# A change to a kernel

A Trainium2 kernel in Tile. Each change is traced through the code before it is run; then its result is given, and at the end why.

## The inputs

From the reference program:

~~~python
D_MODEL = 1024
BATCH = 1
SEQ = 1024
DEPTH = 1
DEC_BATCH = 8
DEC_SEQ = 4
PAST_LEN = 2048
PAGE_SIZE = 128
HEAD_DIM = 64
MIX_WIDTH = D_MODEL
ATT_WIDTH = MIX_WIDTH // 2
CONV_DIM = MIX_WIDTH - ATT_WIDTH
N_Q_HEADS = ATT_WIDTH // HEAD_DIM
N_KV_HEADS = 2
GQA_GROUP = N_Q_HEADS // N_KV_HEADS
CONV_GROUPS = CONV_DIM // HEAD_DIM
CONV_WIDTH = 3
WINDOW = 128
BLOCK = 128
N_BUCKETS = 32
MAX_DISTANCE = 128
D_FF = 2816
D_PLE = 256
RMS_EPS = 1e-6
IN_COLS = ATT_WIDTH + 2 * N_KV_HEADS * HEAD_DIM + 3 * CONV_DIM
NEG_INF = -1e30
kernel_name = "hybrid_swa_shortconv_macaron_decoder_step"
_drawn_inputs = setup_inputs
def setup_inputs(seed: int = 0) -> dict:
    key = jax.random.key(seed)
    ks = jax.random.split(key, 32)
    f32 = jnp.float32
    def nrm(k, shape, scale):
        return jax.random.normal(k, shape, f32) * scale
    def gain(k, shape):
        return 1.0 + 0.05 * jax.random.normal(k, shape, f32)
    win = min(WINDOW, PAST_LEN)
    D = D_MODEL
    return {
        "x_prompt": nrm(ks[0], (BATCH, SEQ, D), 1.0),
        "x_sample": nrm(ks[1], (DEC_BATCH, DEC_SEQ, D), 1.0),
        "p_prompt": nrm(ks[2], (DEPTH, BATCH, SEQ, D_PLE), 1.0),
        "p_sample": nrm(ks[3], (DEPTH, DEC_BATCH, DEC_SEQ, D_PLE), 1.0),
        "cache_k": nrm(ks[4], (DEPTH, DEC_BATCH, win, N_KV_HEADS, HEAD_DIM), 1.0),
        "cache_v": nrm(ks[5], (DEPTH, DEC_BATCH, win, N_KV_HEADS, HEAD_DIM), 1.0),
        "state_conv": nrm(ks[6], (DEPTH, DEC_BATCH, CONV_WIDTH - 1, CONV_DIM), 1.0),
        "rel_bias": nrm(ks[7], (N_BUCKETS, N_Q_HEADS), 0.5),
        "g_ffn1": gain(ks[8], (DEPTH, D)),
        "w1_gate": nrm(ks[9], (DEPTH, D, D_FF), D ** -0.5),
        "w1_up": nrm(ks[10], (DEPTH, D, D_FF), D ** -0.5),
        "w1_down": nrm(ks[11], (DEPTH, D_FF, D), D_FF ** -0.5),
        "g_mix": gain(ks[12], (DEPTH, D)),
        "w_in": nrm(ks[13], (DEPTH, D, IN_COLS), D ** -0.5),
        "q_norm": gain(ks[14], (DEPTH, HEAD_DIM)),
        "k_norm": gain(ks[15], (DEPTH, HEAD_DIM)),
        "sinks": nrm(ks[16], (DEPTH, N_Q_HEADS), 1.0),
        "w_conv": nrm(ks[17], (DEPTH, CONV_WIDTH, CONV_DIM), CONV_WIDTH ** -0.5),
        "w_out": nrm(ks[18], (DEPTH, MIX_WIDTH, D), MIX_WIDTH ** -0.5),
        "g_ffn2": gain(ks[19], (DEPTH, D)),
        "w2_gate": nrm(ks[20], (DEPTH, D, D_FF), D ** -0.5),
        "w2_up": nrm(ks[21], (DEPTH, D, D_FF), D ** -0.5),
        "w2_down": nrm(ks[22], (DEPTH, D_FF, D), D_FF ** -0.5),
        "g_ple": gain(ks[23], (DEPTH, D)),
        "w_ple_gate": nrm(ks[24], (DEPTH, D, D), D ** -0.5),
        "w_ple_proj": nrm(ks[25], (DEPTH, D_PLE, D), D_PLE ** -0.5),
    }
def setup_inputs(seed=0):
    import zlib
    import numpy as np
    out = dict(_drawn_inputs(seed))
    spreads = {}
    factors = {'q_norm': 8.0, 'sinks': 8.0, 'g_ffn2': 3.669, 'g_ple': 7.761}
    for name, (base, spread) in spreads.items():
        noise = np.random.default_rng([zlib.crc32(name.encode()), seed]).standard_normal(out[name].shape)
        drawn = base * np.exp(spread * noise) if base else spread * noise
        out[name] = __import__('jax').numpy.asarray(drawn.astype(out[name].dtype))
    for name, factor in factors.items():
        out[name] = (out[name] * factor).astype(out[name].dtype)
    return out
~~~

## The kernel

This version passes the check below. Parts that the changes do not touch are left out, as marked.

~~~python
from contextlib import ExitStack
import concourse.bass as bass
import concourse.tile as tile
from concourse import mybir
from concourse._compat import with_exitstack
F32 = mybir.dt.float32
F32R = mybir.dt.float32r
I32 = mybir.dt.int32
AF = mybir.ActivationFunctionType
ALU = mybir.AluOpType
AX = mybir.AxisListType
P = 128
D = 1024
KT = 8
SEQ = 1024
NS = 32
NT = 1056
NB = 8
FF = 22
EPS = 1e-6
NEG = -1e30
CS = [0, 384, 768]
CW = [384, 384, 288]
CT = [3, 3, 3]
HC = 528
HH = 264
LEAD = 3
TBL = 383
PITCH = 8 * TBL
G1, GM, G2, GP = 0, 8, 16, 24
WC = 32
GQ, GK = 44, 45
SK, SKS = 46, 54
BD = 56
BO = 64
NVEC = 66
HALF = [slice(0, 64), slice(64, 128)]
ARENA = 49152
OPAT = [
# ... lines 40 to 42 left out
WAT = {5: 31680, 4: 32704, 6: 33728, 7: 34752, 1: 37888, 2: 38912, 3: 39936}
WS = 40960
WRAW = 43008
GAT, NG = 46080, 5
THAT = 48720
PAIRS = 11
UNITS = (1, 2, 3, 5, 6, 7, 4)
PAIRAT = [
# ... lines 51 to 55 left out
DWAT = {5: 31680, 4: 32704, 6: 33728, 7: 34752, 1: 37888, 2: 38656, 3: 39424}
DWS = 40960
DRAW = 42496
W0AT = 7920
FRAG = [1056 * k + 528 for k in (0, 4, 1, 5, 2, 6, 3)]
LASTAT = 40192
FLUSH = [
# ... lines 63 to 65 left out
RES = {4: (2, 0), 7: (1, 0), 8: (2, 1), 9: (3, 0), 10: (0, 0), 11: (1, 1), 12: (3, 1), 13: (0, 1)}
KORD = (1, 5, 2, 6, 3, 7, 0, 4)
XNAT = [
# ... lines 69 to 72 left out
UAT = [40512, 14848, 31680, 33728]
URAW = [42560, 43584]
URAW2 = [6144, 7168]
MIXAT = [0, 3072, 42560]
SLOT = [21504 + 1056 * i for i in range(9)] + [46720, 47776]
# ... lines 78 to 82 left out
):
    nc = tc.nc
    PS = bass.MemoryType.PSUM
    const = ctx.enter_context(tc.tile_pool(name="const", bufs=1))
    work = ctx.enter_context(tc.tile_pool(name="work", bufs=2))
    small = ctx.enter_context(tc.tile_pool(name="small", bufs=2))
    dram = ctx.enter_context(tc.tile_pool(name="dram", bufs=1, space=bass.MemoryType.DRAM))
    mm = ctx.enter_context(tc.tile_pool(name="mm", bufs=5, space=PS))
    sm = ctx.enter_context(tc.tile_pool(name="sm", bufs=3, space=PS))
    base = nc.sbuf_usable_end // 32 * 32 - 4 * ARENA
    placed = {}
    def at(name, o, n, dt=F32, rows=P):
        assert o + n <= ARENA
        key = (name, o, n)
        if key not in placed:
            placed[key] = nc.alloc_sbuf_tensor_at(f"{name}_a{o}", [P, n], dt, offset=base + 4 * o).ap()
        return placed[key][:rows]
    xr = at("x", 0, KT * NT).rearrange("p (k t) -> p k t", k=KT)
    X = [xr[:, k] for k in range(KT)]
    def slot(i, shape, dt, name):
        n = 1
        for s in shape[1:]:
            n *= s
        v = at(name, SLOT[i], n, dt)
        return v.rearrange("p (a b) -> p a b", b=shape[2]) if len(shape) == 3 else v.rearrange("p (a b c) -> p a b c", b=shape[2], c=shape[3]) if len(shape) == 4 else v
    def wtile(name, shape=None, dt=F32):
        return work.tile(shape or [P, HC], dt, name=name, tag="wk", bufs=6)
    def psb(pool=None):
        return (pool or mm).tile([P, 512], F32, name="ps", tag="ps")
# ... lines 112 to 115 left out
    def after(d, fn):
        queue.append((now[0] + d, seq[0], fn))
        seq[0] += 1
    def run_first():
        queue.sort(key=lambda q: q[:2])
        queue.pop(0)[2]()
    def need(flag):
        while flag not in flags:
            run_first()
    RAW, HL = 2, 4
    units, raws, parts = [], {}, {}
    st = {"dma": 0, "split": 0, "done": 0, "end": 0}
    def unit_at(i):
        return WOUT2[i - 22] if 22 <= i < 26 else UAT[(i - 26 if i > 25 else i) % 4]
    def pump_dma():
        while st["dma"] < st["end"] and st["dma"] < st["split"] + RAW:
            i = st["dma"]
            t = at("wraw", 30624 if i in (0, 26) else (URAW2 if 4 <= i < 26 else URAW)[i % 2], 1024)
            nc.sync.dma_start(out=t, in_=units[i])
            raws[i] = t
            st["dma"] += 1
    def split_one():
        i = st["split"]
        pump_dma()
        raw = raws.pop(i)
        hi = at("whi", unit_at(i), 1024, F32R)
        lo = at("wlo", unit_at(i) + 1024, 1024, F32R)
        nc.scalar.copy(out=hi, in_=raw)
        nc.vector.tensor_tensor(out=lo, in0=raw, in1=hi.bitcast(F32), op=ALU.subtract)
        parts[i] = (hi, lo)
        st["split"] += 1
        pump_dma()
    def can_split():
        i = st["split"]
        room = st["done"] >= 18 if 22 <= i < 26 else i < st["done"] + HL
        return i < st["end"] and room
    def wget(i):
        while i not in parts:
            assert can_split(), (i, st)
            split_one()
        return parts[i]
    def wdone(i):
        assert i == st["done"], (i, st)
        parts.pop(i)
        st["done"] += 1
    def tick(split=True):
        now[0] += 1
        if split and can_split():
            split_one()
        while queue and min(queue)[0] <= now[0]:
            run_first()
    def split_next():
        if can_split():
            split_one()
    def drain():
        while queue:
            run_first()
    UNIT = {}
    def add_units(name, ap, n):
        UNIT[name] = len(units)
        for i in range(n):
            units.append(ap[i])
    add_units("win", win, 18)
    add_units("wout", wout, 8)
    add_units("wpg", wpg, 8)
    xin = xT.rearrange("p (k t) -> p k t", k=KT)
    xs_d = dram.tile([P, KT, NT], F32, name="xs_d")
    xm_d = dram.tile([P, KT, NT], F32, name="xm_d")
    hd = dram.tile([6, P, NT], F32, name="hd")
    hop = dram.tile([PAIRS, 7, P, NT], F32, name="hop")
    pp_d = dram.tile([P, KT, NT], F32, name="pp_d")
    vec = const.tile([P, NVEC], F32, name="vec")
    ident = const.tile([P, P], F32, name="ident")
    ones = const.tile([P, 1], F32, name="ones")
# ... lines 190 to 213 left out
    def small_chain(ms, y, n):
        rsqrt_chain((ms, y, small.tile([P, n], F32, name="nt", tag=f"nt{n}", bufs=1 if n > 6 else 2)))
    def tiles_of(c):
        return [(i, i * P, min(P, CW[c] - i * P)) for i in range(CT[c])]
    def cols(c):
        return slice(CS[c], CS[c] + CW[c])
    def square(c, k):
        W = CW[c]
        if k == KORD[0]:
            accs[c] = at("acc", SLOT[10] + CS[c], W)
            nc.scalar.activation(out=accs[c], in_=X[k][:, cols(c)], func=AF.Square)
        else:
            sq = wtile("sq")
            nc.scalar.activation(out=sq[:, :W], in_=X[k][:, cols(c)], func=AF.Square)
            nc.gpsimd.tensor_tensor(out=accs[c], in0=accs[c], in1=sq[:, :W], op=ALU.add)
    def xn_tiles(c):
        W = CW[c]
        xnh[c] = [at("xnh", o, W, F32R) for o in XNAT[c]]
        xnl[c] = [at("xnl", o + W, W, F32R) for o in XNAT[c]]
    def prep(c, k, g):
        if k == KORD[0]:
            xn_tiles(c)
        gc = vec[:, g + k:g + k + 1]
        nc.scalar.activation(out=xnh[c][k], in_=X[k][:, cols(c)], func=AF.Identity, scale=gc)
        nc.vector.scalar_tensor_tensor(out=xnl[c][k], in0=X[k][:, cols(c)], scalar=gc, in1=xnh[c][k].bitcast(F32), op0=ALU.mult, op1=ALU.subtract)
    def rb_of(name, s):
        if name not in rbs:
            rbs[name] = slot(s, [P, NT], F32, "rb")
        return rbs[name]
    def norm_r(c, name, s):
        W = CW[c]
        r = small.tile([P, 3], F32, name="pr", tag=f"pr{c}", bufs=1)
        def sums():
            p2 = psb(sm)
            ms = small.tile([P, 3], F32, name="pms", tag="pms")
            nc.vector.memset(ms, 1.0)
            for i, o, n in tiles_of(c):
                nc.tensor.matmul(p2[:n, i:i + 1], lhsT=accs[c][:, o:o + n], rhs=ones, start=True, stop=True)
            nf = 3 if c < 2 else 2
            nc.vector.tensor_scalar(out=ms[:, :nf], in0=p2[:, :nf], scalar1=1.0 / D, scalar2=EPS, op0=ALU.mult, op1=ALU.add)
            if nf < 3:
                nc.vector.tensor_scalar(out=ms[:NS, 2:3], in0=p2[:NS, 2:3], scalar1=1.0 / D, scalar2=EPS, op0=ALU.mult, op1=ALU.add)
            small_chain(ms, r, 3)
        def spread():
            p3 = psb(sm)
            for i, o, n in tiles_of(c):
                nc.tensor.matmul(p3[:, o:o + n], lhsT=r[:n, i:i + 1].broadcast_to([n, P]), rhs=ident[:n, :n], start=True, stop=True)
            nc.scalar.copy(out=rb_of(name, s)[:, cols(c)], in_=p3[:, :W])
        return sums, spread
    def rbc(name, c):
        return rbs[name][:, CS[c]:CS[c] + CW[c]]
    def mm_group(ps, W, pairs):
        n = len(pairs)
        for k, (wh, wl, xh, xl) in enumerate(pairs):
            nc.tensor.matmul(ps[:, :W], lhsT=wh, rhs=xh, start=(k == 0), stop=False)
            nc.tensor.matmul(ps[:, :W], lhsT=wl, rhs=xh, start=False, stop=False)
            nc.tensor.matmul(ps[:, :W], lhsT=wh, rhs=xl, start=False, stop=(k == n - 1))
    def proj(u, c):
        wh, wl = wget(u)
        ps = psb()
        W = CW[c]
        pairs = [(wh[:, k * P:(k + 1) * P], wl[:, k * P:(k + 1) * P], xnh[c][k], xnl[c][k]) for k in KORD]
        mm_group(ps, W, pairs)
        return ps
    OPS = (1, 5, 2, 6, 7, 3, 4)
    def split(hi, lo, src, neg=False):
        if neg:
            nc.scalar.activation(out=hi, in_=src, func=AF.Identity, scale=-1.0)
            nc.vector.scalar_tensor_tensor(out=lo, in0=src, scalar=-1.0, in1=hi.bitcast(F32), op0=ALU.mult, op1=ALU.subtract)
        else:
            nc.scalar.copy(out=hi, in_=src)
            nc.vector.tensor_tensor(out=lo, in0=src, in1=hi.bitcast(F32), op=ALU.subtract)
    wn_ = [0]
    def wload(gu, j):
        r = []
        for i in range(4):
            t = at("wr", WRAW + 512 * (wn_[0] % 6), 512)
            wn_[0] += 1
            nc.sync.dma_start(out=t, in_=gu[j, i])
            r.append(t)
        return r
    def whl(base):
        return at("wh", base, 512, F32R), at("wl", base + 512, 512, F32R)
    class Weights:
        def __init__(self, gu, j):
            r = wload(gu, j)
            s = [at("ws", WS + 512 * i, 512) for i in range(4)]
            add = nc.gpsimd.tensor_tensor
            add(out=s[0], in0=r[2], in1=r[3], op=ALU.add)
            add(out=s[1], in0=s[0], in1=r[0], op=ALU.add)
            add(out=s[2], in0=r[0], in1=r[2], op=ALU.add)
            add(out=s[3], in0=s[1], in1=r[1], op=ALU.add)
            self.of = {1: r[0], 2: r[1], 3: s[3], 4: r[3], 5: s[0], 6: s[1], 7: s[2]}
            self.w = {}
        def split(self, o):
            self.w[o] = whl(WAT[o])
            split(self.w[o][0], self.w[o][1], self.of[o])
        def __getitem__(self, o):
            return self.w[o]
    def lead_weights(gu, j):
        r = wload(gu, j)
        places = [WAT[6], WAT[7], WAT[3], WS] if j % 2 else [WAT[1], WAT[2], WAT[5], WAT[4]]
        w = []
        for i in range(4):
            w.append(whl(places[i]))
            nc.scalar.copy(out=w[i][0], in_=r[i])
            nc.vector.tensor_tensor(out=w[i][1], in0=r[i], in1=w[i][0].bitcast(F32), op=ALU.subtract)
        return w
    def op_at(c, o):
        if c == 1 and o in (5, 6):
            k0 = 2 * (o - 5)
            return [[(k0 + part + 4 * kp) * NT for kp in range(2)] for part in range(2)]
        return [[OPAT[c][o] + 1056 * part + 528 * kp for kp in range(2)] for part in range(2)]
    def op_t(c, o, part, kp):
        return at(f"b{'hl'[part]}{o}_{c}", op_at(c, o)[part][kp], 2 * HH, F32R)
    def op_pair(c, o, part, kp):
        return op_t(c, o, part, kp).rearrange("p (k t) -> p k t", k=2)
    def op_k(c, o, part, k):
        return op_t(c, o, part, k // 2)[:, HH * (k % 2):HH * (k % 2 + 1)]
    class Quad:
        pops = 2
        def __init__(self, w, c):
            self.w, self.ch, self.follow = w, c, None
            self.then = {}
        def product(self, o, ps, start):
            wh, wl = self.w[o]
            for k in range(4):
                ks = slice(k * P, (k + 1) * P)
                last = k == 3
                bh, bl = op_k(self.ch, o, 0, k), op_k(self.ch, o, 1, k)
                nc.tensor.matmul(ps[:, :HH], lhsT=wh[:, ks], rhs=bh, start=(start and k == 0), stop=False, skip_group_check=True)
                nc.tensor.matmul(ps[:, :HH], lhsT=wl[:, ks], rhs=bh, start=False, stop=False, skip_group_check=True)
                nc.tensor.matmul(ps[:, :HH], lhsT=wh[:, ks], rhs=bl, start=False, stop=last, skip_group_check=True)
        def step(self, o):
            if o == 1:
                self.b = psb()
            elif o == 5:
                self.c = psb()
            elif o == 2:
                self.a = psb()
            ps = self.b if o in (1, 6, 7, 4) else self.c if o in (5, 3) else self.a
            self.product(o, ps, o in (1, 5, 2))
            getattr(self, f"out{o}")()
            if self.follow:
                self.follow.split(o)
            for fn in self.then.get(o, ()):
                fn()
            for _ in range(self.pops):
                if hops:
                    hops.pop(0)()
    hops = []
    def segment(q, p):
        for o, of in ((1, q), (5, q), (7, p), (2, q), (6, q), (3, p), (4, p)):
            if of:
                of.step(o)
    gn = [0]
    def g_tile():
        t = at("g", GAT + 528 * (gn[0] % NG), 528).rearrange("p (i t) -> p i t", i=2)
        gn[0] += 1
        return t
    def th_tile():
        t = at("th", THAT, HH)
        return t
    def hop_dst(pr, c, u, n, part):
        o = part * HC + c * HH
        return hop[pr, u:u + n, :, o:o + HH].rearrange("u p t -> p u t")
    def hop_sums(cell, src):
        sub, add = ALU.subtract, ALU.add
        pool = nc.gpsimd.tensor_tensor
        def t1():
            e, o = cell["s"] = src()
            cell["a"], cell["b"] = tmp3("hta"), tmp3("htb")
            pool(out=cell["a"][:, 0], in0=e[:, 0], in1=e[:, 1], op=sub)
            pool(out=cell["b"][:, 0], in0=e[:, 1], in1=o[:, 1], op=sub)
        def t2():
            e, o = cell["s"]
            pool(out=cell["a"][:, 1], in0=cell["b"][:, 0], in1=e[:, 0], op=sub)
            pool(out=cell["b"][:, 1], in0=cell["a"][:, 1], in1=o[:, 0], op=add)
        return [t1, t2]
    def hop_steps(pr, c, src):
        cell = {}
        e0 = [at("sge", FRAG[0] + HH * part, HH, F32R) for part in range(2)]
        two = [[at("sg", FRAG[1 + 2 * i + part], HC, F32R) for part in range(2)] for i in range(3)]
        v2 = lambda t: t.rearrange("p (i t) -> p i t", i=2)
        def store(i):
            for part in range(2):
                nc.sync.dma_start(out=hop_dst(pr, c, 1 + 2 * i, 2, part), in_=v2(two[i][part]).bitcast(F32))
        def store_e():
            for part in range(2):
                nc.sync.dma_start(out=hop[pr, 0, :, part * HC + c * HH:part * HC + (c + 1) * HH], in_=e0[part].bitcast(F32))
        return hop_sums(cell, src) + [
            lambda: split(e0[0], e0[1], cell["s"][0][:, 0]),
            lambda: split(v2(two[0][0]), v2(two[0][1]), cell["s"][1]),
            store_e,
            lambda: split(v2(two[1][0]), v2(two[1][1]), cell["a"]),
            lambda: store(0),
            lambda: split(v2(two[2][0]), v2(two[2][1]), cell["b"], True),
            lambda: store(1),
            lambda: store(2),
        ]
    def hop_last(pr, c, src):
        cell = {}
        e0 = at("sgl", LASTAT, HH, F32R)
        def parts(u, n, hi, t, neg=False):
            split(hi, t.bitcast(F32R), t, neg)
            for part, v in enumerate((hi.bitcast(F32), t)):
                if n == 1:
                    nc.sync.dma_start(out=hop[pr, u, :, part * HC + c * HH:part * HC + (c + 1) * HH], in_=v)
                else:
                    nc.sync.dma_start(out=hop_dst(pr, c, u, n, part), in_=v)
        new = lambda: wtile("hhi", shape=[P, 2, HH], dt=F32R)
        return hop_sums(cell, src) + [
            lambda: parts(1, 2, new(), cell["s"][1]),
            lambda: parts(0, 1, e0, cell["s"][0][:, 0]),
            lambda: parts(3, 2, new(), cell["a"]),
            *[lambda: None] * 5,
            lambda: parts(5, 2, new(), cell["b"], True),
        ]
    gs = {}
    def from_ring(pr, c):
        return lambda: (gs.pop((2 * pr, c)), gs.pop((2 * pr + 1, c)))
    def from_hd(pr, c):
        t = [tmp3("hd0"), tmp3("hd1")]
        for i in range(2):
            nc.sync.dma_start(out=t[i].rearrange("p i t -> p (i t)"), in_=hd[(2 * pr + i) % 16, :, c * HC:(c + 1) * HC])
        return lambda: t
    class GateUp(Quad):
        def __init__(self, w, j, c):
            super().__init__(w, c)
            self.j = j
            self.g = gs[j, c] = g_tile()
        def silu(self, i):
            th = th_tile()
            g = self.g[:, i]
            nc.scalar.activation(out=th, in_=g, func=AF.Tanh, scale=0.5)
            nc.vector.scalar_tensor_tensor(out=g, in0=th, scalar=1.0, in1=g, op0=ALU.add, op1=ALU.mult)
        def out1(self):
            nc.scalar.copy(out=self.g[:, 0], in_=self.b[:, :HH])
        def out5(self):
            pass
        def out2(self):
            nc.vector.tensor_tensor(out=self.g[:, 0], in0=self.a[:, :HH], in1=self.g[:, 0], op=ALU.add)
            self.silu(0)
        def out6(self):
            nc.scalar.copy(out=self.g[:, 1], in_=self.b[:, :HH])
        def out7(self):
            self.u = wtile("u", shape=[P, HH])
            nc.vector.tensor_copy(out=self.u, in_=self.c[:, :HH])
            nc.vector.scalar_tensor_tensor(out=self.u, in0=self.b[:, :HH], scalar=-1.0, in1=self.u, op0=ALU.mult, op1=ALU.subtract)
        def out3(self):
            nc.vector.tensor_tensor(out=self.g[:, 1], in0=self.c[:, :HH], in1=self.g[:, 1], op=ALU.add)
            self.silu(1)
            nc.gpsimd.tensor_tensor(out=self.g[:, 1], in0=self.g[:, 1], in1=self.u, op=ALU.mult)
        def out4(self):
            nc.vector.scalar_tensor_tensor(out=self.g[:, 0], in0=self.b[:, :HH], scalar=-1.0, in1=self.g[:, 0], op0=ALU.mult, op1=ALU.mult)
            if self.j < 4 or self.j >= FF - 2:
                nc.sync.dma_start(out=hd[self.j % 16, :, self.ch * HC:(self.ch + 1) * HC], in_=self.g.rearrange("p i t -> p (i t)"))
    def lead_group(w, j, c, g):
        def halfmm(row, h):
            ps = psb()
            blocks = [(w[2 * row], (1, 0)[h]), (w[2 * row + 1], (2, 3)[h])]
            for bi, ((wh, wl), o) in enumerate(blocks):
                for k in range(4):
                    ks = slice(k * P, (k + 1) * P)
                    bh, bl = op_k(c, o, 0, k), op_k(c, o, 1, k)
                    first, last = bi == 0 and k == 0, bi == 1 and k == 3
                    nc.tensor.matmul(ps[:, :HH], lhsT=wh[:, ks], rhs=bh, start=first, stop=False)
                    nc.tensor.matmul(ps[:, :HH], lhsT=wl[:, ks], rhs=bh, start=False, stop=False)
                    nc.tensor.matmul(ps[:, :HH], lhsT=wh[:, ks], rhs=bl, start=False, stop=last)
            return ps
# ... lines 484 to 496 left out
    def in_order(on):
        if on:
            manual.append(tc.manual_schedule())
            manual[-1].__enter__()
        else:
            manual.pop().__exit__(None, None, None)
    nacc = [None, None]
    nrb = [None, None]
    def chunk(k, c):
        return X[k][:, c * HC:(c + 1) * HC]
    def n_square(c, k):
        e = k % 2
        if k == 0:
            nacc[c] = [None, None]
        if k < 2:
            nacc[c][e] = wtile("acc")
            nc.scalar.activation(out=nacc[c][e], in_=chunk(k, c), func=AF.Square)
        else:
            sq = wtile("sq")
            nc.scalar.activation(out=sq, in_=chunk(k, c), func=AF.Square)
            eng = nc.vector if e else nc.gpsimd
            eng.tensor_tensor(out=nacc[c][e], in0=nacc[c][e], in1=sq, op=ALU.add)
    def n_stat(c):
        acc = nacc[c]
        p2 = psb(sm)
        ms = small.tile([P, 2, 3], F32, name="nms", tag="nms")
        r = small.tile([P, 2, 3], F32, name="nr", tag="nr")
# ... lines 524 to 541 left out
    def block(c, kk, h):
        o = c * HC + h * HH
        return xr[:, kk:kk + 2, o:o + HH]
    def split_op(c, o, kp, src, neg=False):
        split(op_pair(c, o, 0, kp), op_pair(c, o, 1, kp), src, neg)
    def n_y(c, kp, g, j):
        for i in range(2):
            kk = 2 * kp + i + 4 * j
            nc.vector.scalar_tensor_tensor(
                out=chunk(kk, c), in0=chunk(kk, c), scalar=vec[:, g + kk:g + kk + 1], in1=nrb[c], op0=ALU.mult, op1=ALU.mult,
            )
        for h in range(2):
            split_op(c, ((1, 0), (2, 3))[j][h], kp, block(c, 2 * kp + 4 * j, h))
    tmp3 = lambda name: wtile(name, shape=[P, 2, HH])
    def n_t5(c, kp):
        t = tmp3("nt1")
        nc.gpsimd.tensor_tensor(out=t, in0=block(c, 2 * kp, 0), in1=block(c, 2 * kp, 1), op=ALU.subtract)
        split_op(c, 5, kp, t)
    tcell = {}
    def n_t7(c, kp):
        t = tcell[c, kp] = tmp3("nt3")
        nc.gpsimd.tensor_tensor(out=t, in0=block(c, 2 * kp, 1), in1=block(c, 2 * kp + 4, 1), op=ALU.subtract)
        split_op(c, 7, kp, t, True)
    def n_t6(c, kp):
        t = tmp3("nt2")
        nc.gpsimd.tensor_tensor(out=t, in0=tcell[c, kp], in1=block(c, 2 * kp, 0), op=ALU.subtract)
        split_op(c, 6, kp, t)
        tcell[c, kp] = t
    def n_t4(c, kp):
        t = tmp3("nt4")
        nc.gpsimd.tensor_tensor(out=t, in0=tcell[c, kp], in1=block(c, 2 * kp + 4, 0), op=ALU.add)
        split_op(c, 4, kp, t, True)
    def chunk0_steps(g):
        return [lambda: n_stat(0)] + [lambda kp=kp, j=j: n_y(0, kp, g, j) for j in range(2) for kp in range(2)]
    def gate_up(gu, g, lw, steps, down):
        lead = {0: lw}
        bg = list(steps)
        def run(j, c, per=1):
            for _ in lead_group(lead[j], j, c, g_tile()):
                for _ in range(per):
                    if bg:
                        bg.pop(0)()
                now[0] += 1
        n1 = len(bg)
        lead[1] = lead_weights(gu, 1)
        run(0, 0, -(-n1 // 8))
        run(1, 0, -(-n1 // 8))
        while bg:
            bg.pop(0)()
        for kp in range(2):
            for f in (n_t5, n_t7, n_t6, n_t4):
                bg.append(lambda f=f, kp=kp: f(0, kp))
        for kp in range(2):
            bg.append(lambda kp=kp: n_t5(1, kp))
        run(0, 1)
        lead[2] = lead_weights(gu, 2)
        run(1, 1)
        run(2, 0)
        while bg:
            bg.pop(0)()
        run(2, 1)
        w = Weights(gu, LEAD)
        for o in OPS:
            w.split(o)
        for kp in range(2):
            for f in (n_t7, n_t6, n_t4):
                f(1, kp)
        prev = None
        for j in range(LEAD, FF):
            for c in range(2):
                q = GateUp(w, j, c)
                if c:
                    q.follow = w = Weights(gu, j + 1) if j + 1 < FF else down.w[0]
                assert not hops
                if j >= 6 and j % 2 == 0:
                    hops.extend(hop_steps(j // 2 - 1, c, from_ring(j // 2 - 1, c)))
                elif j in (5, 7):
                    hops.extend(hop_steps((j - 5) // 2, c, from_hd((j - 5) // 2, c)))
                if j == FF - 1 and c == 0:
                    in_order(True)
                if j == FF - 1:
                    down.first(q)
                    if c:
                        down.w[0].sums()
                        down.w[1] = down.weights(1)
                segment(q, prev)
                prev = q
                if j == FF - 2 and c:
                    down.w = {0: down.weights(0)}
                if j == 8 and c == 1 and gu is w1gu:
                    bias_table()
        return prev
    dn_ = [0]
    class DownWeights(Weights):
        def __init__(self, dn, i):
            row, p0, p1 = FLUSH[i]
            n = self.n = (p1 - p0) * P
            self.r = []
            for b in range(4):
                if i == 0:
                    t = at("dr0", W0AT + P * b, P)
                else:
                    t = at("dr", DRAW + 384 * (dn_[0] % 6), 384)[:, :n]
                    dn_[0] += 1
                nc.sync.dma_start(out=t, in_=dn[row, b, :, p0 * P:p1 * P])
                self.r.append(t)
        def sums(self):
            n, r = self.n, self.r
            s = [at("dws", DWS + 384 * i, 384)[:, :n] for i in range(4)]
            add = nc.gpsimd.tensor_tensor
            add(out=s[0], in0=r[2], in1=r[3], op=ALU.add)
            add(out=s[1], in0=s[0], in1=r[0], op=ALU.add)
            add(out=s[2], in0=r[0], in1=r[2], op=ALU.add)
            add(out=s[3], in0=s[1], in1=r[1], op=ALU.add)
            self.of = {1: r[0], 2: r[1], 3: s[3], 4: r[3], 5: s[0], 6: s[1], 7: s[2]}
            self.w = {}
        def split(self, o):
            b = DWAT[o]
            self.w[o] = at("vh", b, 384, F32R)[:, :self.n], at("vl", b + 384, 384, F32R)[:, :self.n]
            split(self.w[o][0], self.w[o][1], self.of[o])
    def unit(pr, o, dt=F32R):
        return at("pair", PAIRAT[pr % 4][o], NT, dt)
    class DownQuad(Quad):
        pops = 1
        def __init__(self, w, c, flush, done):
            super().__init__(w, c)
            self.row, self.p0, self.p1 = flush
            self.done = done
        def product(self, o, ps, start):
            wh, wl = self.w[o]
            n = self.p1 - self.p0
            for i in range(n):
                ks = slice(i * P, (i + 1) * P)
                u = unit(self.p0 + i, o)
                bh, bl = (u[:, part * HC + self.ch * HH:part * HC + (self.ch + 1) * HH] for part in range(2))
                nc.tensor.matmul(ps[:, :HH], lhsT=wh[:, ks], rhs=bh, start=(start and i == 0), stop=False, skip_group_check=True)
                nc.tensor.matmul(ps[:, :HH], lhsT=wl[:, ks], rhs=bh, start=False, stop=False, skip_group_check=True)
                nc.tensor.matmul(ps[:, :HH], lhsT=wh[:, ks], rhs=bl, start=False, stop=(i == n - 1), skip_group_check=True)
        def put(self, ps, up, h, first=False):
            o = self.ch * HC + h * HH
            x = X[self.row + 4 * up][:, o:o + HH]
            f = (0.25, -0.25)[up]
            if first and self.p0 == 0:
                nc.scalar.activation(out=x, in_=ps[:, :HH], func=AF.Identity, scale=f)
            else:
                nc.vector.scalar_tensor_tensor(out=x, in0=ps[:, :HH], scalar=f, in1=x, op0=ALU.mult, op1=ALU.add)
        def out1(self):
            self.put(self.b, 0, 0, True)
        def out5(self):
            pass
        def out2(self):
            self.put(self.a, 0, 0)
        def out6(self):
            self.put(self.b, 0, 1, True)
        def out7(self):
            self.put(self.b, 1, 1, True)
            self.put(self.c, 1, 1)
        def out3(self):
            self.put(self.c, 0, 1)
        def out4(self):
            self.put(self.b, 1, 0, True)
            now[0] += 1
            if self.done:
                self.done()
    class Down:
        def __init__(self, dn, src, hook, end):
            self.dn, self.src, self.hook, self.end = dn, src, hook, end
        def weights(self, i):
            return DownWeights(self.dn, i)
        def load(self, pr, *ops):
            for o in ops:
                nc.gpsimd.dma_start(out=unit(pr, o), in_=hop[pr, UNITS.index(o)])
        def residual(self, m, c):
            t = wtile("res")
            s = slice(c * HC, (c + 1) * HC)
            nc.sync.dma_start(out=t, in_=self.src[:, m, s])
            return lambda: nc.gpsimd.tensor_tensor(out=X[m][:, s], in0=X[m][:, s], in1=t, op=ALU.add)
        def first(self, q):
            ld = self.load
            if q.ch == 0:
                q.then = {
                    1: [lambda: ld(0, 1, 5)], 5: [lambda: ld(0, 7), lambda: ld(1, 1)], 2: [lambda: ld(0, 2, 6)],
                    6: [lambda: ld(1, 5, 7)], 7: [lambda: ld(1, 2, 6)], 3: [lambda: ld(0, 3, 4)], 4: [lambda: ld(1, 3, 4)],
                }
        def run(self, prev):
            w = self.w[0]
            last_use = {}
            for i, (row, p0, p1) in enumerate(FLUSH):
                for pr in range(p0, p1):
                    last_use[pr] = i
            last_row = {f[0]: i for i, f in enumerate(FLUSH)}
            for i, f in enumerate(FLUSH):
                nxt = None
                for c in range(2):
                    if c and i + 1 < len(FLUSH):
                        nxt = self.w[i + 1]
                        nxt.sums()
                    done = (lambda r=f[0], c=c: self.hook(r, c)) if last_row[f[0]] == i and f[0] else None
                    q = DownQuad(w, c, f, done)
                    if c:
                        q.follow = nxt
                        if i in (0, 2):
                            for o in UNITS:
                                q.then[o] = [lambda pr=2 + i // 2, o=o: self.load(pr, o)]
                        for pr in range(f[1], f[2]):
                            if last_use[pr] == i and pr + 4 < PAIRS:
                                for o in UNITS:
                                    q.then.setdefault(o, []).append(lambda pr=pr, o=o: self.load(pr + 4, o))
                    if i in (4, 5) and c:
                        src = from_hd(10, i - 4)
                    if i in (5, 6) and c == 0:
                        hops.extend(hop_last(10, i - 5, src))
                    if i == len(FLUSH) - 1 and c:
                        q.then[2] = [split_one]
                    if c == 0:
                        res = [self.residual(m, RES[i][1]) for m in (RES[i][0], RES[i][0] + 4)] if i in RES else []
                    else:
                        for fn in res:
                            fn()
                    segment(q, prev)
                    prev = q
                    if c and i + 2 < len(FLUSH):
                        self.w[i + 2] = self.weights(i + 2)
                    if (i, c) in ((len(FLUSH) - 2, 1), (len(FLUSH) - 1, 0)):
                        st["end"] = self.end - 3 * c
                        pump_dma()
                w = nxt
            segment(None, prev)
            self.hook(0, 0)
            split_one()
            self.hook(0, 1)
    tb_d = dram.tile([8, TBL], F32, name="tb_d")
    rep_d = dram.tile([P, PITCH], F32, name="rep_d")
    bs_d = dram.tile([P, 2, 132], F32, name="bs_d")
    def bias_table():
        tb = const.tile([33, 8], F32, name="tb")
        oh = wtile("oh", shape=[33, TBL])
        nc.gpsimd.dma_start(out=tb, in_=table)
        nc.gpsimd.dma_start(out=oh, in_=onehot)
        ps = psb(sm)
        nc.tensor.matmul(ps[:8, :TBL], lhsT=tb, rhs=oh, start=True, stop=True)
        t = wtile("tbv", shape=[8, TBL])
        nc.vector.tensor_copy(out=t, in_=ps[:8, :TBL])
        nc.gpsimd.dma_start(out=tb_d, in_=t)
        flat = tb_d.rearrange("h m -> (h m)")
        nc.gpsimd.dma_start(out=rep_d, in_=flat.unsqueeze(0).broadcast_to([P, PITCH]))
    pv = peT.rearrange("p (k t) -> p k t", k=2)
    PL = 14784
    praw = [at("praw", PL + 1056 * k, 1056) for k in range(2)]
    ph = [at("peh", PL + 2112 + 1056 * k, 1056, F32R) for k in range(2)]
    pl = [at("pel", PL + 4224 + 1056 * k, 1056, F32R) for k in range(2)]
    qraw = [at("wppr", PL + 6336 + 1024 * k, 1024) for k in range(2)]
    qh = [at("wpph", PL + 8384 + 1024 * k, 1024, F32R) for k in range(2)]
    ql = [at("wppl", PL + 10432 + 1024 * k, 1024, F32R) for k in range(2)]
    pout = [at("po", PL + 12480 + 528 * i, 528) for i in range(4)]
    def pe_load(raw, src, s):
        for k in range(2):
            nc.sync.dma_start(out=raw[k][:, s], in_=src(k)[:, s])
    def pe_split(raw, hi, lo, s):
        for k in range(2):
            nc.scalar.copy(out=hi[k][:, s], in_=raw[k][:, s])
            nc.vector.tensor_tensor(out=lo[k][:, s], in0=raw[k][:, s], in1=hi[k][:, s].bitcast(F32), op=ALU.subtract)
    pn = [0]
    def pe_group(m, c):
        o = pout[pn[0] % 4]
        pn[0] += 1
        for h in range(2):
            ps = psb()
            s = slice(c * HC + h * HH, c * HC + (h + 1) * HH)
            ms = slice(m * P, (m + 1) * P)
            for k in range(2):
                nc.tensor.matmul(ps[:, :HH], lhsT=qh[k][:, ms], rhs=ph[k][:, s], start=(k == 0), stop=False)
                nc.tensor.matmul(ps[:, :HH], lhsT=ql[k][:, ms], rhs=ph[k][:, s], start=False, stop=False)
                nc.tensor.matmul(ps[:, :HH], lhsT=qh[k][:, ms], rhs=pl[k][:, s], start=False, stop=(k == 1))
            if h:
                nc.scalar.copy(out=o[:, h * HH:(h + 1) * HH], in_=ps[:, :HH])
            else:
                nc.vector.tensor_copy(out=o[:, h * HH:(h + 1) * HH], in_=ps[:, :HH])
        nc.sync.dma_start(out=pp_d[:, m, c * HC:(c + 1) * HC], in_=o)
    wsrc = lambda k: wpp[k]
    psrc = lambda k: pv[:, k]
    s0, s1 = slice(0, 512), slice(512, 1024)
    t0_, t1_ = slice(0, HC), slice(HC, NT)
    pe_load(qraw, wsrc, s0)
    pe_load(praw, psrc, t0_)
    for k in range(KT):
        (nc.scalar if k % 2 else nc.sync).dma_start(out=chunk(k, 0), in_=xin[:, k, 0:HC])
    pe_load(praw, psrc, t1_)
    pe_load(qraw, wsrc, s1)
    pe_split(qraw, qh, ql, s0)
    pe_split(praw, ph, pl, t0_)
    steps0 = chunk0_steps(G1)
    for k in range(KT):
        n_square(0, k)
    steps0.pop(0)()
    for m in range(4):
        pe_group(m, 0)
    pe_split(praw, ph, pl, t1_)
    while steps0:
        steps0.pop(0)()
    lw1 = lead_weights(w1gu, 0)
    for k in range(KT):
        nc.sync.dma_start(out=chunk(k, 1), in_=xin[:, k, HC:NT])
    for m in range(4):
        pe_group(m, 1)
    pe_split(qraw, qh, ql, s1)
    for m in range(4, 8):
        for c in range(2):
            pe_group(m, c)
    for k in range(KT):
        n_square(1, k)
    def chunk1_steps(g):
        return [lambda: n_stat(1)] + [lambda kp=kp, j=j: n_y(1, kp, g, j) for j in range(2) for kp in range(2)]
    def norm_hook(g, xm):
        def hook(r, ch):
            for m in (r, r + 4):
                if ch == 0:
                    prep(0, m, g)
            for c in ((0,), (1, 2))[ch]:
                for m in (r, r + 4):
                    square(c, m)
            if ch and xm:
                for m in (r, r + 4):
                    nc.sync.dma_start(out=xm_d[:, m], in_=X[m])
        return hook
    def first_units(U, name, g, evac):
        nst = [norm_r(c, name, 9) for c in range(3)]
        def preps(c, n):
            for k in KORD[4 * n:4 * n + 4]:
                prep(c, k, g)
        def group(u, c):
            ps = proj(U + u, c)
            if c == 2:
                wdone(U + u)
            tick(c == 2)
            return ps
# ... lines 878 to 936 left out
    def k_evac(c, ps):
        W = CW[c]
# ... lines 939 to 942 left out
        def stat():
            p2 = psb(sm)
            ms = small.tile([P, 3, 2], F32, name="kms", tag="kms")
            r = small.tile([P, 3, 2], F32, name="kr", tag="kr")
# ... lines 947 to 972 left out
    def v_evac(c, ps):
        W = CW[c]
        vT = wtile("vT")
        nc.vector.tensor_tensor(out=vT[:, :W], in0=ps[:, :W], in1=rbc("nm", c), op=ALU.mult)
        def tr():
            p2 = psb(sm)
            for i, o, n in tiles_of(c):
                nc.tensor.transpose(out=p2[:n, o:o + P], in_=vT[:, o:o + n], identity=ident)
            nf = 3 if c < 2 else 2
            nc.scalar.copy(out=vtm[:, 3 * c:3 * c + nf], in_=p2[:, :nf * P].rearrange("p (i d) -> p i d", d=P))
            flags.add(("v", c))
            if c == 2:
                nc.scalar.copy(out=vsm, in_=p2[:NS, 256:384])
                nc.sync.dma_start(out=vwp, in_=vtm[:, 7])
                for b in range(8):
                    nc.sync.dma_start(out=vws[b, 124:128], in_=vsm[4 * b:4 * b + 4])
# ... lines 989 to 992 left out
    def q_evac(i, c, ps):
        W = CW[c]
# ... lines 995 to 999 left out
        def stat():
# ... lines 1001 to 1007 left out
            flags.add(("q", i, c))
            if i == 3 and c == 2:
                rqf = rq.rearrange("p t i h -> p (t i h)")
                small_chain(msq.rearrange("p t i h -> p (t i h)"), rqf, 72)
# ... lines 1012 to 1014 left out
    def q_sample():
        p2 = psb(sm)
        for i in range(4):
            for kv in range(2):
                nc.tensor.matmul(p2[kv * 64:(kv + 1) * 64, i * NS:(i + 1) * NS], lhsT=rq[:NS, 8, i, kv:kv + 1].broadcast_to([NS, 64]), rhs=ident[:NS, :NS], start=True, stop=True)
        nc.vector.tensor_tensor(out=qs, in0=mix[2][:, 0:4, 256:288], in1=p2[:, :P].rearrange("p (i t) -> p i t", t=NS), op=ALU.mult)
        for kv in range(2):
            nc.vector.tensor_tensor(
                out=bn[:, kv], in0=bs[:, kv, 128:132].unsqueeze(1).broadcast_to([P, 8, 4]),
                in1=vec[:, BD:BD + 8].unsqueeze(2).broadcast_to([P, 8, 4]), op=ALU.add,
            )
        flags.add("qs")
    tasks = []
    def block_tasks(b):
# ... lines 1029 to 1032 left out
        S, PT, cell = [None, None], [None, None], {}
        def split():
            qh = slot(8, [P, 4, 2, P], F32R, "qh")
            ql = at("ql", 31008, 512, F32R).rearrange("p (i q) -> p i q", i=4)
            cell["q"] = qh, ql
            for kv in range(2):
                own, other = HALF[kv], HALF[1 - kv]
                q = mix[c][own, :, qo:qo + P][:, 0:4]
                nc.scalar.copy(out=qh[own, :, kv], in_=q)
                nc.scalar.copy(out=qh[other, :, kv], in_=q)
                nc.vector.tensor_tensor(out=ql[own], in0=q, in1=qh[own, :, kv].bitcast(F32), op=ALU.subtract)
# ... lines 1044 to 1064 left out
        def softmax(kv):
            s = S[kv]
            mx = small.tile([P, 4], F32, name="mx", tag="mx")
# ... lines 1068 to 1070 left out
            dm = small.tile([P, 4], F32, name="dm", tag="dm")
            nm = small.tile([P, 4], F32, name="nm", tag="nm")
            den = small.tile([P, 4], F32, name="den", tag="den")
# ... lines 1074 to 1081 left out
        def trans(kv):
            pt = slot(6 + kv, [P, 2, 512], F32, "PT")
            PT[kv] = pt
            for kt in range(kw // P):
                ps = psb(sm)
                for i in range(4):
                    nc.tensor.transpose(out=ps[:, i * P:(i + 1) * P], in_=S[kv][:, i, kt * P:(kt + 1) * P], identity=ident)
                (nc.scalar.copy if kt else nc.vector.tensor_copy)(out=pt[:, kt], in_=ps)
        def av():
            ps = psb(sm)
            nk = kw // P
            for kt in range(nk):
                for kv in range(2):
                    r_ = slice(kv * 64, kv * 64 + 64)
                    nc.tensor.matmul(ps[r_], lhsT=vtm[:, (b - 1 if b else 0) + kt, r_], rhs=PT[kv][:, kt], start=(kt == 0), stop=(kt == nk - 1))
            nc.scalar.copy(out=mix[c][:, 0:4, qo:qo + P], in_=ps.rearrange("p (i q) -> p i q", q=P))
            flags.add(("att", b))
        return [(0, split), (1, lambda: scores(0)), (2, lambda: scores(1)), (3, lambda: trans(0)), (4, lambda: trans(1)), (7, av)]
    def sample_tasks():
        S, PT = [None, None], [None, None]
        def scores(kv):
# ... lines 1103 to 1115 left out
            mx = small.tile([P, 1], F32, name="smx", tag="smx")
            dm = small.tile([P, 1], F32, name="sdm", tag="sdm")
            nm = small.tile([P, 1], F32, name="snm", tag="snm")
            den = small.tile([P, 1], F32, name="sden", tag="sden")
# ... lines 1120 to 1144 left out
        def av():
            ps = psb(sm)
            both = [slice(kv * 64, kv * 64 + 64) for kv in range(2)]
            for b in range(8):
                for kv, r_ in enumerate(both):
                    nc.tensor.matmul(ps[r_, :P], lhsT=vct[:, b, r_], rhs=PT[kv][0][:, b], start=(b == 0), stop=False)
            for kv, r_ in enumerate(both):
                nc.tensor.matmul(ps[r_, :P], lhsT=vsm[:, r_], rhs=PT[kv][1], start=False, stop=True)
            nc.scalar.copy(out=mix[2][:, 0:4, 256:288], in_=ps[:, :P].rearrange("p (i t) -> p i t", t=NS))
            flags.add(("att", 8))
        return [(0, lambda: scores(0)), (1, lambda: scores(1)), (5, lambda: trans(0)), (6, lambda: trans(1)), (8, av)]
    def later(lst, t0):
        for d, fn in lst:
            after(t0 + d, fn)
    def kvq_evac(u, c, ps):
        if u == 0:
            k_evac(c, ps)
        elif u == 1:
            v_evac(c, ps)
        else:
            q_evac(u - 2, c, ps)
        if u == 1 and c == 1:
            st["end"] = 26
    first_units(U0, "nm", GM, kvq_evac)
# ... lines 1169 to 1177 left out
    PERIOD = 3
# ... lines 1179 to 1182 left out
    for b in order:
        lst = sample_tasks() if b == "s" else block_tasks(b)
        for d, fn in lst:
            att.append((h0 + d, len(att), fn))
        h0 += 4 if b != "s" else 9
    att.sort(key=lambda a: a[:2])
    hnow = [0]
    def half():
        hnow[0] += 1
        while att and att[0][0] <= hnow[0]:
            att.pop(0)[2]()
    def proj2(u, c):
        wh, wl = wget(u)
        ps = psb()
        W = CW[c]
        for k in range(KT):
            ks = slice(k * P, (k + 1) * P)
            nc.tensor.matmul(ps[:, :W], lhsT=wh[:, ks], rhs=xnh[c][k], start=(k == 0), stop=False)
            nc.tensor.matmul(ps[:, :W], lhsT=wl[:, ks], rhs=xnh[c][k], start=False, stop=False)
            nc.tensor.matmul(ps[:, :W], lhsT=wh[:, ks], rhs=xnl[c][k], start=False, stop=(k == KT - 1))
            if k == 3:
                half()
        return ps
    def split_mix(c):
        W = CW[c]
        xn_tiles(c)
        def one(k0):
            for k in range(k0, k0 + 2):
                nc.scalar.copy(out=xnh[c][k], in_=mix[c][:, k])
                nc.vector.tensor_tensor(out=xnl[c][k], in0=mix[c][:, k], in1=xnh[c][k].bitcast(F32), op=ALU.subtract)
            if k0 + 2 < KT:
                after(1, lambda: one(k0 + 2))
            else:
                flags.add(("mx", c))
        def begin():
            for b in [3 * c, 3 * c + 1, 3 * c + 2]:
                while ("att", b) not in flags:
                    att.pop(0)[2]()
            one(0)
        after(1, begin)
    ucol = at("ucol", 35776, 72).rearrange("p (i n) -> p i n", i=4)
    for i in range(4):
# ... lines 1225 to 1227 left out
        for c in range(3):
            W = CW[c]
# ... lines 1230 to 1251 left out
            if c == 2:
                us = small.tile([P, 8, 6], F32, name="us", tag="us", bufs=1)
# ... lines 1254 to 1273 left out
    def load_xm(ks):
        for k in ks:
            nc.sync.dma_start(out=X[k], in_=xm_d[:, k])
    UO = UNIT["wout"]
    def out_group(m, c):
        need(("mx", c))
        ps = proj(UO + m, c)
        x = X[m][:, cols(c)]
        nc.vector.tensor_tensor(out=x, in0=x, in1=ps[:, :CW[c]], op=ALU.add)
# ... lines 1283 to 1288 left out
    for m, c in order:
        if (m, c) == (0, 1):
            while st["split"] < 26:
                split_one()
            load_xm(range(5, KT))
# ... lines 1294 to 1300 left out
        if c == 2:
            n_square(1, m)
            nc.sync.dma_start(out=xs_d[:, m, HC:NT], in_=X[m][:, HC:NT])
            if steps0:
                steps0.pop(0)()
            if m == 4:
                lw2 = lead_weights(w2gu, 0)
# ... lines 1308 to 1311 left out
    UG = UNIT["wpg"]
    pgate, pproj = {}, {}
    def ple_proj(m):
        pproj[m] = at("pp", SLOT[m % 6], NT)
        nc.sync.dma_start(out=pproj[m], in_=pp_d[:, m])
    def ple_gate(m, c):
        pgate[m, c] = proj(UG + m, c)
        tick()
    def ple(m, c):
        W = CW[c]
        psg = pgate.pop((m, c))
        th = wtile("pth")
        nc.vector.tensor_tensor(out=th[:, :W], in0=psg[:, :W], in1=rbc("np", c), op=ALU.mult)
        nc.scalar.activation(out=th[:, :W], in_=th[:, :W], func=AF.Tanh, scale=0.5)
        t = wtile("pt")
        nc.vector.scalar_tensor_tensor(out=t[:, :W], in0=th[:, :W], scalar=1.0, in1=pproj[m][:, cols(c)], op0=ALU.add, op1=ALU.mult)
        x = X[m][:, cols(c)]
        nc.vector.scalar_tensor_tensor(out=x, in0=t[:, :W], scalar=0.5, in1=x, op0=ALU.mult, op1=ALU.add)
        nc.sync.dma_start(out=yT[:, m * NT + CS[c]:m * NT + CS[c] + W], in_=x)
    ple_proj(0)
    def gate_evac(m, c, ps):
        pgate[m, c] = ps
        if c == 0 and m < 3:
            ple_proj(m + 1)
        if m == 3 and c == 0:
            st["end"] = 34
        ple(m, c)
# ... lines 1339 to 1351 left out
def _onehot():
    import math
    import numpy as np
    m = np.arange(TBL)
    d = 255 - m
    df = np.maximum(d, 1).astype(np.float32)
    large = 16 + (np.log(df / np.float32(16)) / np.float32(math.log(8)) * np.float32(16)).astype(np.int32)
    b = np.where(d < 16, np.maximum(d, 0), np.minimum(large, 31))
    b = np.where((d >= 0) & (d < 128), b, 32)
    return (np.arange(33)[:, None] == b[None]).astype(np.float32)
def _cols(w):
    n = w.shape[1] // P
    return w.reshape(8, P, n, P).transpose(2, 1, 0, 3).reshape(n, P, 1024)
def kernel(**inputs):
# ... lines 1366 to 1380 left out
    vec[:, GQ] = np.tile(a["q_norm"][0], 2)
    vec[:, GK] = np.tile(a["k_norm"][0], 2)
# ... lines 1383 to 1391 left out
    def ffn_in(g, u):
        both = np.stack([_cols(a[g][0]), _cols(a[u][0])], axis=1)
        return both.reshape(FF, 2, P, 2, 512).transpose(0, 1, 3, 2, 4).reshape(FF, 4, P, 512)
    def ffn_out(d):
        t = a[d][0].reshape(PAIRS, 2, P, 2, 4, P)
        return t.transpose(4, 3, 1, 2, 0, 5).reshape(4, 4, P, PAIRS * P)
# ... lines 1398 to 1417 left out
    args = [nc.dram_tensor(n, v.shape, F32, kind="ExternalInput").ap() for n, v in arrays.items()]
    outs = [(P, KT * (SEQ + NS)), (P, P), (P, P), (P, 4, 2), (P, NB, P), (NB, P, P), (P, 4, 16)]
    args += [nc.dram_tensor(f"out_{i}_dram", s, F32, kind="ExternalOutput").ap() for i, s in enumerate(outs)]
    with tile.TileContext(nc, schedule_with_timeline_sim=True) as tc:
        tile_decoder_layer(tc, *args)
    res = _run(nc, [arrays], core_ids=[0]).results[0]
    yT, kwpT, vwp, cvp, kwsT, vws, cvs = (np.asarray(res[f"out_{i}_dram"]) for i in range(len(outs)))
    y = yT.reshape(P, KT, NT).transpose(2, 1, 0).reshape(NT, D)
    return (
# ... lines 1427 to 1436 left out
~~~

## The check

Each version is built for the chip and then run in the instruction-level simulator with its race detector on. The run must end, and the outputs must be finite and agree with the reference within bounds. A version can fail by a data race, a semaphore race, a deadlock, NaN or inf, wrong values, a read of memory that it has not written, or a refusal by the build. The simulator fills memory that was never written with NaN and refuses most reads of bytes that still belong to an earlier tile. Tile gives a tile its slot at its first write; tiles of one tag take their slots in the order in which the code first writes them, while other ready work may be reordered; a deadlock over slots is found when the kernel is built.

## Change 1, to the kernel above

~~~diff
--- before.py
+++ after.py
@@ -332,6 +332,7 @@
         return op_t(c, o, part, k // 2)[:, HH * (k % 2):HH * (k % 2 + 1)]
     class Quad:
         pops = 2
+        behind = {o: 0 for o in OPS}
         def __init__(self, w, c):
             self.w, self.ch, self.follow = w, c, None
             self.then = {}
@@ -355,13 +356,17 @@
             self.product(o, ps, o in (1, 5, 2))
             getattr(self, f"out{o}")()
             if self.follow:
-                self.follow.split(o)
+                behind.append((steps[0] + self.behind[o], lambda: self.follow.split(o)))
+            while behind and behind[0][0] <= steps[0]:
+                behind.pop(0)[1]()
+            steps[0] += 1
             for fn in self.then.get(o, ()):
                 fn()
             for _ in range(self.pops):
                 if hops:
                     hops.pop(0)()
     hops = []
+    behind, steps = [], [0]
     def segment(q, p):
         for o, of in ((1, q), (5, q), (7, p), (2, q), (6, q), (3, p), (4, p)):
             if of:
@@ -663,6 +668,7 @@
         return at("pair", PAIRAT[pr % 4][o], NT, dt)
     class DownQuad(Quad):
         pops = 1
+        behind = {1: 1, 5: 2, 2: 2, 6: 3, 7: 1, 3: 1, 4: 2}
         def __init__(self, w, c, flush, done):
             super().__init__(w, c)
             self.row, self.p0, self.p1 = flush
@@ -753,6 +759,8 @@
                         hops.extend(hop_last(10, i - 5, src))
                     if i == len(FLUSH) - 1 and c:
                         q.then[2] = [split_one]
+                    if i == len(FLUSH) - 2 and c:
+                        q.behind = Quad.behind
                     if c == 0:
                         res = [self.residual(m, RES[i][1]) for m in (RES[i][0], RES[i][0] + 4)] if i in RES else []
                     else:
~~~

### Trace

1. The hunks.
 - `Quad` gains a class dict `behind = {o: 0 for o in OPS}`.
 - `step` queues `self.follow.split(o)` with a due count instead of calling it. It then drains the list `behind` and increments `steps[0]`. Buffers touched: sources `dr0`/`dr`/`dws` or `wr`/`ws`, destinations `vh`/`vl` or `wh`/`wl`.
 - `behind, steps = [], [0]` are new locals of the kernel function.
 - `DownQuad` gets delays {1: 1, 5: 2, 2: 2, 6: 3, 7: 1, 3: 1, 4: 2}.
 - The second-last flush, c=1, gets `q.behind = Quad.behind`.
 No pool tag, PSUM tile or shape changes.

2. Names. Does `behind` in `step` find the dict? A method does not see class scope, so it is the list; `self.behind[o]` is the dict. `OPS` is a local of the enclosing kernel function, so the class body can read it. The lambda captures `self` and `o`, both per call. `gate_up` has its own parameter `steps`, which shadows only there.

3. Gate-up. Each delay is 0 and the list is empty, so each split pops in the step that queued it, before `q.then`, as formerly. `down.w[0]` follows the last GateUp quad with zeros too, so the raw `dr0` tiles in the X region are read at the old points.

4. Down timeline. A full segment makes seven calls: 1q, 5q, 7p, 2q, 6q, 3p, 4p. Let call 0 be op 1 of flush i, c=1, whose `follow` is w[i+1]. Its ops fall at 1:0, 5:1, 2:3, 6:4, then 7:9, 3:12, 4:13. Due counts: 1, 3, 5, 7, 10, 13, 15. They are increasing, so the FIFO head blocks nothing within a flush.

5. Is each split emitted before its first product? The next quad (i+1, c=0) uses op 1 at call 7, op 5 at 8, 2 at 10, 6 at 11, 7 at 16, 3 at 19, 4 at 20. Op 6 is tightest among the early ones: its split comes after the product of call 7 and before call 11. Op 4: 15 before 20. All precede use. The old parts at `DWAT[o]` had their last reader in the c=1 step that queued the split, so a later write is safer.

6. Are raw sources overwritten first? `self.w[i + 2] = self.weights(i + 2)` runs after call 6. With w[i+1] in ring slots n..n+3, w[i+2] takes n+4, n+5, n, n+1, hitting r[0] and r[1] of w[i+1]. Those feed op 1 and op 2, split at calls 1 and 5. Both precede the load. Op 4 reads r[3], slot n+3, which w[i+3] rewrites only after call 20; it splits at 15.

7. Are the sums overwritten? `nxt.sums()` for the next flush runs just before call 14 and writes all four `dws` tiles. Ops 5, 6, 7, 3 read s[0], s[1], s[2], s[3] at calls 3, 7, 10 and 13. The last is exactly the final call before `sums`, and the drain comes inside that call, so it fits. Op 4 at 15 reads no sum.

8. A hook crossing: op 6 now comes after call 6, where `out4` of the c=0 quad may run `prep`. `XNAT` is left out. However, xn must survive to the projections, while `DWS` and `DWAT` are rewritten by later flushes whenever this delay applies. The passing code's surviving xn therefore cannot lie there. At call 13 the hook has ch=1, which squares and stores, with no `prep`.

9. Tail. At the second-last flush, c=1, op 1 is queued at call 14 behind the older op 4 due at 15. Both go out at 15, along with op 5; op 1 is needed at 21. The rest run immediately, and op 4 of the last weights splits at call 27. `pump_dma` after the last flush's c=0 segment may load raw unit 1 at 43584, over ring slots 2 to 5 (42496 to 44800). It is emitted after call 27, hence after every split. The earlier pump, after call 20, concerns the unit at 30624, outside ring and sums, provided `self.end - 3` admits only one unit; the value of `end` is in lines not printed, and those splits run at their old points except ops 1 and 5, done by 15.

10. List at the end: the last c=1 quad has `follow` None, so nothing is queued, and the list is empty before the second FFN. `split_one` writes 40512 to 42560, over `dws`, at `then[2]` of the last c=1 quad, long after the last sum was read.

11. Engines. Moved instructions are the same ScalarE copy and VectorE subtract on SBUF; none takes a pool slot. `in_order(True)` fixes emission order, and each producer still precedes its consumer, so no cycle arises. Tile derives the waits from the accesses in that order.

12. Forecast: a pass is expected. The riskiest access is op 3's late read of s[3], closed by the drain inside call 13, ahead of `nxt.sums()`; next is op 2's r[1], closed by call 5 ahead of `self.weights(i + 2)`. Residual risk lies in unprinted address tables.

Verdict before the run: it passes the check (chance of passing: 90 in 100).

### Result

The version passed the check. It also gave the right result on a Trainium2 chip.

## Why change 1 passed

A near version read memory that it had not written, or went out of bounds:

~~~text
RuntimeError: Attempt to read data for sbuf tensor dr_a43648_6032 (id: 277) accessed memory that's potentially conflicting with
  - wraw_a43584_8953 (line 98, id: 382)
~~~

From that version to this one:

~~~diff
--- before.py
+++ after.py
@@ -760,4 +760,6 @@
                     if i == len(FLUSH) - 1 and c:
                         q.then[2] = [split_one]
+                    if i == len(FLUSH) - 2 and c:
+                        q.behind = Quad.behind
                     if c == 0:
                         res = [self.residual(m, RES[i][1]) for m in (RES[i][0], RES[i][0] + 4)] if i in RES else []
~~~

The tightest place is the raw weights of the last flush against the first projection units. `pump_dma` puts `wraw` at `URAW[1]` = 43584, 1024 words, up to 44608. Ring slot 3 of `dr` is 42496 + 3·384 = 43648 to 44032, wholly inside it. Counting `step` calls from op 1 of the third-last flush's c=1 quad, the second-last flush's c=1 quad does op 4 at call 27, and the pump for `(len(FLUSH) - 1, 0)` follows that segment.

With the `DownQuad` delays, op 4 would split at 27 + 2 = 29, after the raw load was issued. `q.behind = Quad.behind` makes the delay 0, so the split comes out inside call 27, ahead of the load.

The near version lacks just those two lines. Its message names `dr_a43648` read against `wraw_a43584`. It does not name the split, but op 4 (`4: r[3]`) is the only raw-reading split due after that pump: op 1 is due by 15, op 2 at 19, the others read sums. So op 4 is likely the reader. The length of `FLUSH` is not printed; 14 entries would put `r[3]` in slot 3.

The deciding rule comes from the message: the simulator refuses most reads of bytes that another tensor has since taken.

The trace in hindsight. Step 9 decided it: "op 4 of the last weights splits at call 27", before the pump.

Step 9 has two slips. "ring slots 2 to 5 (42496 to 44800)": 42496 starts slot 0; slot 2 starts at 43264. "except ops 1 and 5": op 5 is queued at call 15 with delay 0 and leaves in that call, its old point; of those splits only op 1 is late.

Step 9's proviso on `self.end - 3` and step 8's inference about `XNAT` rested on left-out lines. The pass settles, for the simulator, that unit 1 is not loaded over unread weights; the chip run gave the right result too. Step 12 ranked op 3 and op 2 as riskiest, though the near version broke at the pump step 9 had closed.

To carry over. When reads of a reused ring are delayed by a fixed count, check the last trips, where the next phase's loads take the same bytes under another name, and compare each delayed read's call number with the call after which that load is issued.
